# Retention stage: the seven-product (Winograd) projections for values and gates accumulate in PSUM, and the query projection moves to the same scheme

A Trainium2 kernel in Tile, reviewed for correctness before it was run.

## The reference

~~~python
import jax, jax.numpy as jnp
from jax import lax
import numpy as np
D_MODEL = 1024
BATCH = 1
SEQ = 512
DEPTH = 1
N_META = 16
CHUNK = 128
PAD = CHUNK - N_META
RET_HEADS = 4
RET_DK = D_MODEL // RET_HEADS
RET_DV = 2 * RET_DK
SB_HEADS = D_MODEL // 64
SB_DH = 64
D_FF = -(-8 * D_MODEL // (3 * 256)) * 256
ROPE_BASE = 10000.0
NORM_EPS = 1e-6
GN_EPS = 1e-5
PROJ_SPLIT = (
    RET_HEADS * RET_DK,
    RET_HEADS * RET_DK,
    RET_HEADS * RET_DV,
    RET_HEADS * RET_DV,
    SB_HEADS * SB_DH,
    SB_HEADS * SB_DH,
    SB_HEADS * SB_DH,
    D_MODEL,
    D_MODEL,
)
PROJ_WIDTH = sum(PROJ_SPLIT)
kernel_name = "hybrid_retention_stickbreaking_block"
def rmsnorm(x, g):
    xf = x.astype(jnp.float32)
    y = xf * lax.rsqrt(jnp.mean(xf * xf, axis=-1, keepdims=True) + NORM_EPS)
    return (y * g.astype(jnp.float32)).astype(x.dtype)
def rotary(x, pos):
    half = x.shape[-1] // 2
    inv = ROPE_BASE ** (-jnp.arange(half, dtype=jnp.float32) / half)
    ang = pos[:, None] * inv[None, :]
    cos, sin = jnp.cos(ang), jnp.sin(ang)
    x1, x2 = x[..., :half], x[..., half:]
    return jnp.concatenate([x1 * cos - x2 * sin, x1 * sin + x2 * cos], axis=-1)
def retention_chunkwise(q, k, v):
    B, H, Lp, dk = q.shape
    dv = v.shape[-1]
    n = Lp // CHUNK
    log_g = jnp.log1p(-(2.0 ** (-5.0 - jnp.arange(H, dtype=jnp.float32))))
    idx = jnp.arange(CHUNK, dtype=jnp.float32)
    diff = idx[:, None] - idx[None, :]
    decay = jnp.where(diff >= 0, jnp.exp(log_g[:, None, None] * jnp.maximum(diff, 0.0)), 0.0)
    zeta = jnp.exp(log_g[:, None] * (CHUNK - 1.0 - idx))[:, :, None]
    xi = jnp.exp(log_g[:, None] * (idx + 1.0))[:, :, None]
    g_chunk = jnp.exp(log_g * CHUNK)[:, None, None]
    qc = q.reshape(B, H, n, CHUNK, dk)
    kc = k.reshape(B, H, n, CHUNK, dk)
    vc = v.reshape(B, H, n, CHUNK, dv)
    scores = jnp.einsum('bhncd,bhnsd->bhncs', qc, kc) * decay[:, None]
    inner = jnp.einsum('bhncs,bhnse->bhnce', scores, vc)
    def step(state, inp):
        q_i, k_i, v_i = inp
        cross = jnp.einsum('bhcd,bhde->bhce', q_i, state) * xi
        state = g_chunk * state + jnp.einsum('bhsd,bhse->bhde', k_i, v_i * zeta)
        return state, cross
    s0 = jnp.zeros((B, H, dk, dv), jnp.float32)
    _, cross = lax.scan(step, s0, (qc.transpose(2, 0, 1, 3, 4), kc.transpose(2, 0, 1, 3, 4), vc.transpose(2, 0, 1, 3, 4)))
    out = inner + cross.transpose(1, 2, 0, 3, 4)
    return out.reshape(B, H, Lp, dv)
def head_groupnorm(y):
    mu = jnp.mean(y, axis=-1, keepdims=True)
    var = jnp.mean(jnp.square(y - mu), axis=-1, keepdims=True)
    return (y - mu) * lax.rsqrt(var + GN_EPS)
def stick_breaking(q, k, v):
    Lp, d = q.shape[2], q.shape[3]
    scale = d ** -0.5
    outs = []
    for i in range(Lp // CHUNK):
        lk = (i + 1) * CHUNK
        q_blk = q[:, :, i * CHUNK:lk]
        k_pre, v_pre = k[:, :, :lk], v[:, :, :lk]
        z = jnp.einsum('bhtd,bhsd->bhts', q_blk, k_pre) * scale
        t_pos = i * CHUNK + jnp.arange(CHUNK)
        s_pos = jnp.arange(lk)
        valid = (s_pos[None, :] < t_pos[:, None]) & (s_pos[None, :] >= PAD)
        log_not = jnp.where(valid, jax.nn.log_sigmoid(-z), 0.0)
        after = lax.cumsum(log_not, axis=3, reverse=True) - log_not
        a = jnp.where(valid, jnp.exp(jax.nn.log_sigmoid(z) + after), 0.0)
        outs.append(jnp.einsum('bhts,bhse->bhte', a, v_pre))
    return jnp.concatenate(outs, axis=2)
def hybrid_mixer(hn, w_in, w_ret_out, w_sb_out, w_out):
    B, L, _ = hn.shape
    dtype = hn.dtype
    proj = hn @ w_in
    rq, rk, rv, rg, sq, sk, sv, ga, gb = jnp.split(proj, list(np.cumsum(PROJ_SPLIT)[:-1]), axis=-1)
    def heads(t, h):
        t = t.reshape(B, L, h, -1).transpose(0, 2, 1, 3).astype(jnp.float32)
        return jnp.pad(t, ((0, 0), (0, 0), (PAD, 0), (0, 0)))
    def merge_heads(t):
        t = t[:, :, PAD:]
        return t.transpose(0, 2, 1, 3).reshape(B, L, -1)
    pos = jnp.arange(L + PAD, dtype=jnp.float32) - PAD
    q_r = rotary(heads(rq, RET_HEADS), pos) * (RET_DK ** -0.5)
    k_r = rotary(heads(rk, RET_HEADS), pos)
    y_ret = head_groupnorm(retention_chunkwise(q_r, k_r, heads(rv, RET_HEADS)))
    y_ret = (jax.nn.silu(rg.astype(jnp.float32)) * merge_heads(y_ret)).astype(dtype) @ w_ret_out
    y_sb = merge_heads(stick_breaking(heads(sq, SB_HEADS), heads(sk, SB_HEADS), heads(sv, SB_HEADS)))
    y_sb = y_sb.astype(dtype) @ w_sb_out
    merged = jax.nn.sigmoid(ga) * y_ret + jax.nn.sigmoid(gb) * y_sb
    return merged @ w_out
def swiglu(hn, w_ffn_in, w_ffn_out):
    a, b = jnp.split(hn @ w_ffn_in, 2, axis=-1)
    return (jax.nn.silu(a) * b) @ w_ffn_out
def setup_inputs(seed: int = 0) -> dict:
    key = jax.random.key(seed)
    ks = jax.random.split(key, 12)
    f32 = jnp.float32
    nrm = lambda k, shape, fan: jax.random.normal(k, shape, f32) * (fan ** -0.5)
    gain = lambda k: 1.0 + 0.02 * jax.random.normal(k, (DEPTH, D_MODEL), f32)
    return {
        "x": jax.random.normal(ks[0], (BATCH, SEQ, D_MODEL), f32),
        "meta_tokens": jax.random.normal(ks[1], (N_META, D_MODEL), f32),
        "w_in": nrm(ks[2], (DEPTH, D_MODEL, PROJ_WIDTH), D_MODEL),
        "w_ret_out": nrm(ks[3], (DEPTH, RET_HEADS * RET_DV, D_MODEL), RET_HEADS * RET_DV),
        "w_sb_out": nrm(ks[4], (DEPTH, SB_HEADS * SB_DH, D_MODEL), SB_HEADS * SB_DH),
        "w_out": nrm(ks[5], (DEPTH, D_MODEL, D_MODEL), D_MODEL),
        "w_ffn_in": nrm(ks[6], (DEPTH, D_MODEL, 2 * D_FF), D_MODEL),
        "w_ffn_out": nrm(ks[7], (DEPTH, D_FF, D_MODEL), D_FF),
        "norm_mix_pre": gain(ks[8]),
        "norm_mix_post": gain(ks[9]),
        "norm_ffn_pre": gain(ks[10]),
        "norm_ffn_post": gain(ks[11]),
    }
def reference(x, meta_tokens, w_in, w_ret_out, w_sb_out, w_out, w_ffn_in, w_ffn_out,
              norm_mix_pre, norm_mix_post, norm_ffn_pre, norm_ffn_post):
    B = x.shape[0]
    meta = jnp.broadcast_to(meta_tokens.astype(x.dtype)[None], (B, N_META, x.shape[-1]))
    h = jnp.concatenate([meta, x], axis=1)
    for l in range(DEPTH):
        mix = hybrid_mixer(rmsnorm(h, norm_mix_pre[l]), w_in[l], w_ret_out[l], w_sb_out[l], w_out[l])
        h = h + rmsnorm(mix, norm_mix_post[l])
        ff = swiglu(rmsnorm(h, norm_ffn_pre[l]), w_ffn_in[l], w_ffn_out[l])
        h = h + rmsnorm(ff, norm_ffn_post[l])
    return h[:, N_META:]
_drawn_inputs = setup_inputs
def setup_inputs(seed=0):
    import zlib
    import numpy as np
    out = dict(_drawn_inputs(seed))
    spreads = {}
    factors = {'norm_mix_post': 3.466, 'norm_ffn_pre': 3.518, 'norm_ffn_post': 4.904}
    for name, (base, spread) in spreads.items():
        noise = np.random.default_rng([zlib.crc32(name.encode()), seed]).standard_normal(out[name].shape)
        drawn = base * np.exp(spread * noise) if base else spread * noise
        out[name] = __import__('jax').numpy.asarray(drawn.astype(out[name].dtype))
    for name, factor in factors.items():
        out[name] = (out[name] * factor).astype(out[name].dtype)
    return out
~~~

## The kernel before

This version passed the check below.

Parts that the change does not touch are left out, as marked.

~~~python
from contextlib import ExitStack
import numpy as np
import concourse.bass as bass
import concourse.tile as tile
from concourse import mybir
from concourse.masks import make_identity
from concourse._compat import with_exitstack
F32 = mybir.dt.float32
F32R = mybir.dt.float32r
AF = mybir.ActivationFunctionType
ALU = mybir.AluOpType
PSUM = bass.MemoryType.PSUM
P = 128
NM = 16
T = 512
L = NM + T
NT = T // P
D = 1024
KD = D // P
RH, DK, DV = 4, 256, 512
SH, DH = 16, 64
FF = 2816
NF = FF // P
O_RQ, O_RK, O_RV, O_RG = 0, 1024, 2048, 4096
O_SQ, O_SK, O_SV, O_GA, O_GB = 6144, 7168, 8192, 9216, 10240
LS = "left"
RS = "right"
# ... lines 28 to 46 left out
):
# ... lines 48 to 51 left out
    ps_p = ctx.enter_context(tc.tile_pool(name="ps_p", bufs=2, space=PSUM))
    ps_b = ctx.enter_context(tc.tile_pool(name="ps_b", bufs=2, space=PSUM))
    ps_ac = ctx.enter_context(ExitStack())
    ps_a = ps_ac.enter_context(tc.tile_pool(name="ps_a", bufs=2, space=PSUM))
    third, turns_p = [], [0]
    def bank_p():
        turns_p[0] += 1
        pool = third[0] if third and turns_p[0] % 3 == 0 else ps_p
        return pool.tile([P, 512], F32, tag="p", name="pp")
    def bank_a():
        return ps_a.tile([P, 2, 512], F32, tag="a", name="pa")
    def bank_b():
        return ps_b.tile([P, 512], F32, tag="b", name="pb")
    cst = ctx.enter_context(tc.tile_pool(name="cst", bufs=1, side=LS, reuse_waits="tile"))
    wraw = ctx.enter_context(tc.tile_pool(name="wraw", bufs=4, side=LS, reuse_waits="tile"))
    wun = ctx.enter_context(tc.tile_pool(name="wun", bufs=5, side=LS, reuse_waits="tile"))
    ident = cst.tile([P, P], F32, name="ident")
    make_identity(nc, ident)
    nhalf = cst.tile([P, 1], F32, name="nhalf")
# ... lines 71 to 73 left out
    def keep(ins):
        return tc.keep_in_program_order(ins) if pinned[0] else ins
    def mm(*args, **kw):
        return keep(nc.tensor.matmul(*args, **kw))
    def turned(dst, src, idn):
        return keep(nc.tensor.transpose(dst, src, idn))
    def lo_of(lo, src, hi):
        return nc.vector.tensor_tensor(lo, src, hi.bitcast(F32), op=ALU.subtract)
    def split(hi, lo, src):
        ins = nc.scalar.activation(hi, src, AF.Copy)
        if split_in_order[0]:
            tc.keep_in_program_order(ins)
# ... lines 86 to 88 left out
    def stand_behind(ins, prev):
        if prev is not None:
            order = mybir.DependencyInfo(mybir.DependencyClass.NoSync, mybir.DependencyReason.DATA)
            tc.add_manual_dep(ins.ins, prev.ins.name, order, reason="turns")
    def raw_of(src):
        raw = wraw.tile([P, src.shape[0] // P, src.shape[1]], F32, tag="raw", name="raw")
        nc.sync.dma_start(raw, src.rearrange("(k p) c -> p k c", p=P))
        return raw
    def load_units(src, kn, cn, views, wun=wun):
        raws = [raw_of(src[ks * P : (ks + kl) * P, cs : cs + cl]) for ks, kl, cs, cl in views]
        res = []
        for raw, (ks, kl, cs, cl) in zip(raws, views):
            wh = wun.tile([P, kl, cl], F32R, tag="wh", name="wh")
            wl = wun.tile([P, kl, cl], F32R, tag="wl", name="wl")
            ins = split(wh, wl, raw)
            if turns:
                stand_behind(ins, turns.pop(0))
            res.append((wh, wl))
        return res
    def feat_units(src, kn=KD):
        cn = src.shape[1]
        return load_units(src, kn, cn, [(0, kn, c, P) for c in range(0, cn, P)])
    def feat_mm(dst, unit, xh, xl, kn=KD):
        wh, wl = unit
        for k in range(kn):
            mm(dst, wh[:, k, :], xh(k), start=(k == 0), stop=False)
            mm(dst, wh[:, k, :], xl(k), start=False, stop=False)
            mm(dst, wl[:, k, :], xh(k), start=False, stop=(k == kn - 1))
    def tok_mm(dst, units, xh, xl, first=True, last=True, k0=0):
        n = sum(u[0].shape[1] for u in units)
        i = 0
        for wh, wl in units:
            for kk in range(wh.shape[1]):
                k = k0 + i
                mm(dst, xh(k), wh[:, kk, :], start=(first and i == 0), stop=False)
                mm(dst, xh(k), wl[:, kk, :], start=False, stop=False)
                i += 1
                mm(dst, xl(k), wh[:, kk, :], start=False, stop=(last and i == n))
    def rstd_of(dst, ss, eps, scale, n=P):
        nc.vector.tensor_scalar(dst, ss, scale, eps, op0=ALU.mult, op1=ALU.add)
        nc.gpsimd.tensor_tensor(dst, dst, nhalf[:n], op=ALU.pow)
# ... lines 130 to 132 left out
    H, KH = T // 2, KD // 2
    class Tokens:
        def __init__(self, xT, xL, off):
            self.xT, self.xL, self.off, self.sums, self.owed = xT, xL, off, {}, {}
        def quarter(self, i, j):
            k, t = slice(KH * i, KH * (i + 1)), slice(self.off + H * j, self.off + H * (j + 1))
            return self.xT[:, k, t], self.xL[:, k, t]
        def room(self, pool):
            self.th = pool.tile([P, 4, KH, H], F32R, name="th", bufs=1)
            self.tl = pool.tile([P, 4, KH, H], F32R, name="tl", bufs=1)
            for n in range(4):
                self.sums[n + 1] = (self.th[:, n], self.tl[:, n])
        def row_steps(self, k, t, u):
            b11, b12, b21, b22 = [[v[:, k, :].bitcast(F32) for v in self.quarter(i, j)] for i in range(2) for j in range(2)]
            t1, t2, t3, t4 = [t[:, n, :] for n in range(4)]
            def op(d, p, q, o):
                tc.keep_in_program_order(nc.gpsimd.tensor_tensor(d, p, q, op=o))
            steps = []
            for d, p, q in ((t1, b12, b11), (t3, b22, b12)):
                steps += [(d, p[0], q[0], ALU.subtract), (u, p[1], q[1], ALU.subtract), (d, d, u, ALU.add)]
            for d, p, q in ((t2, b22, t1), (t4, b21, t2)):
                steps += [(d, p[0], q, ALU.subtract), (d, d, p[1], ALU.add)]
            for s in steps:
                yield op(*s)
            nc.scalar.activation(self.th[:, :, k, :], t, AF.Copy)
            self.owed[k] = lambda: lo_of(self.tl[:, :, k, :], t, self.th[:, :, k, :])
        def operand(self, name):
            h, l = self.quarter(int(name[1]) - 1, int(name[2]) - 1) if name[0] == "b" else self.sums[int(name[1])]
            return (lambda k: h[:, k, :]), (lambda k: l[:, k, :])
    PRODUCTS = [("a11", "b11"), ("a12", "b21"), ("s2", "t2"), ("s3", "t3"), ("s1", "t1"), ("s4", "b22"), ("a22", "t4")]
    def wun_split(v):
        wh = wun.tile([P, v.shape[1], v.shape[2]], F32R, tag="wh", name="wh")
        wl = wun.tile([P, v.shape[1], v.shape[2]], F32R, tag="wl", name="wl")
        split(wh, wl, v)
        return wh, wl
    def feat_quarters(src, sums, pin=False):
        raw1, raw2 = raw_of(src[:, 0:P]), raw_of(src[:, P:])
        A11, A12 = raw1[:, 0:KH, :], raw1[:, KH:KD, :]
        A21, A22 = raw2[:, 0:KH, :], raw2[:, KH:KD, :]
        x = sums.tile([P, KD, P], F32, tag="st", name="st")
        y = sums.tile([P, KD, P], F32, tag="st", name="st")
        S1, S2, S3, S4 = y[:, 0:KH, :], x[:, 0:KH, :], x[:, KH:KD, :], y[:, KH:KD, :]
        for d, p, q, op in ((S1, A21, A22, ALU.add), (S2, S1, A11, ALU.subtract), (S3, A11, A21, ALU.subtract), (S4, A12, S2, ALU.subtract)):
            ins = nc.gpsimd.tensor_tensor(d, p, q, op=op)
            if pin:
                tc.keep_in_program_order(ins)
        f, g = slice(0, KH), slice(KH, KD)
        a, b, c, d = wun_split(raw1), wun_split(x), wun_split(y), wun_split(A22)
        cut = lambda u, k: (u[0][:, k, :], u[1][:, k, :])
        return dict(a11=cut(a, f), a12=cut(a, g), s2=cut(b, f), s3=cut(b, g), s1=cut(c, f), s4=cut(c, g), a22=d)
    def tok_quarters(src, sums=None):
        half = src.shape[0] // 2
        A11, A21, A22, A12 = [raw_of(src[half * i : half * (i + 1), 256 * c : 256 * (c + 1)]) for i, c in ((0, 0), (0, 1), (1, 1), (1, 0))]
        u = {}
        u["a11"] = wun_split(A11)
        u["a12"] = wun_split(A12)
        if sums is None:
            u["a22"] = wun_split(A22)
            nc.gpsimd.tensor_tensor(A22, A21, A22, op=ALU.add)
            nc.gpsimd.tensor_tensor(A21, A11, A21, op=ALU.subtract)
            nc.gpsimd.tensor_tensor(A11, A22, A11, op=ALU.subtract)
            nc.gpsimd.tensor_tensor(A12, A12, A11, op=ALU.subtract)
            u["s2"], u["s3"], u["s1"], u["s4"] = [wun_split(a) for a in (A11, A21, A22, A12)]
            return u
        x = sums.tile([P, KH, 256], F32, tag="st", name="st")
        y = sums.tile([P, KH, 256], F32, tag="st", name="st")
        for d, p, q, op in ((y, A11, A21, ALU.subtract), (A21, A21, A22, ALU.add), (x, A21, A11, ALU.subtract), (A12, A12, x, ALU.subtract)):
            for k in range(0, KH, 2):
                nc.gpsimd.tensor_tensor(d[:, k : k + 2], p[:, k : k + 2], q[:, k : k + 2], op=op)
        u["s2"], u["s3"], u["s1"] = wun_split(x), wun_split(y), wun_split(A21)
        u["s4"], u["a22"] = wun_split(A12), wun_split(A22)
        return u
    def seven(product, bank1, bank2, ub, after=lambda n: None):
        n = ub.shape[-1]
        p1 = bank1()
        product(0, p1)
        nc.scalar.activation(ub[:, 1, :], p1, AF.Copy)
        p = bank2()
        product(1, p[:, 0, :])
        after(1)
        product(2, p[:, 1, :])
        nc.vector.tensor_tensor(ub[:, 0:2, :], p, ub[:, 1:2, :].to_broadcast([P, 2, n]), op=ALU.add)
        p = bank1()
        product(3, p)
        nc.vector.tensor_tensor(ub[:, 2, :], p, ub[:, 1, :], op=ALU.add)
        p = bank1()
        product(4, p)
        nc.vector.tensor_tensor(ub[:, 1:4:2, :], p.rearrange("p (o n) -> p o n", o=1).to_broadcast([P, 2, n]), ub[:, 1:3, :], op=ALU.add)
        p = bank2()
        product(5, p[:, 0, :])
        product(6, p[:, 1, :])
        after(6)
        nc.vector.tensor_tensor(ub[:, 1:3, :], p, ub[:, 1:3, :], op=ALU.add)
    def feat_seven(u, tok, ub):
        def product(n, dst):
            a, b = PRODUCTS[n]
            feat_mm(dst, u[a], *tok.operand(b), KH)
        one = iter([bank_p, bank_p, lambda: bank_a()[:, 0, :]])
        seven(product, lambda: next(one)()[:, :H], lambda: bank_b().rearrange("p (a b) -> p a b", a=2), ub)
    def tok_seven(u, tok, ub, **kw):
        def product(n, dst):
            a, b = PRODUCTS[n]
            xh, xl = tok.operand(b)
            wh, wl = u[a]
            for s in range(2):
                ts_ = slice(s * P, (s + 1) * P)
                tok_mm(dst[:, s * 256 : (s + 1) * 256], [(wh, wl)], lambda k: xh(k)[:, ts_], lambda k: xl(k)[:, ts_])
        one = iter([bank_p, bank_p, bank_b])
        seven(product, lambda: next(one)(), bank_a, ub, **kw)
    hpool = ctx.enter_context(ExitStack())
    hn = hpool.enter_context(tc.tile_pool(name="hn", bufs=1, side=LS, reuse_waits="tile"))
    hT = hn.tile([P, KD, L], F32R, name="hT")
    hL = hn.tile([P, KD, L], F32R, name="hL")
    xm = hn.tile([P, KD, 48], F32R, name="xm")
    def xtok(k):
        return hT[:, k, NM:]
    def ltok(k):
        return hL[:, k, NM:]
    def meta_mm(dst, units):
        i = 0
        n = sum(u[0].shape[1] for u in units)
        for wh, wl in units:
            for kk in range(wh.shape[1]):
                mm(dst, xm[:, i, :], wh[:, kk, :], start=(i == 0), stop=False)
                i += 1
                mm(dst, xm[:, i - 1, :], wl[:, kk, :], start=False, stop=(i == n))
    NGE = 3
    spill = ctx.enter_context(tc.tile_pool(name="spill", bufs=1, space=bass.MemoryType.DRAM))
    mS_d = spill.tile([P, KD, T], F32, name="mS_d")
    gb_d = spill.tile([P, KD, T], F32, name="gb_d")
    ga_d = spill.tile([P, NGE, T], F32, name="ga_d")
    tpc = ExitStack()
    tpool = tpc.enter_context(tc.tile_pool(name="tpool", bufs=1, side=LS, reuse_waits="tile"))
    tokens = Tokens(hT, hL, NM)
    tokens.room(tpool)
    s2y = ExitStack()
    ypool = s2y.enter_context(tc.tile_pool(name="ypool", bufs=1, side=RS, reuse_waits="tile"))
    ysb = ypool.tile([P, KD, T], F32, name="ysb")
    class Work:
        def __init__(self):
            self.items, self.cur, self.units = [], None, {}
        def add(self, load, steps):
            self.items.append((load, steps))
        def step(self):
            while True:
                if self.cur is None:
                    if not self.items:
# ... lines 280 to 293 left out
    def merge(main, work, cols):
# ... lines 295 to 297 left out
        for w, fn in pieces:
            fn()
            owed += cols * w / total
            while owed > 0:
# ... lines 302 to 304 left out
                owed -= n
    def feat_steps(dst, unit, xh, xl, kn=KD):
        wh, wl = unit
        for k in range(kn):
# ... lines 309 to 311 left out
            yield 3 * xh(k).shape[-1]
    def tok_steps(dst, units, xh, xl):
        n = sum(u[0].shape[1] for u in units)
        k = 0
# ... lines 316 to 322 left out
    with tc.tile_pool(name="s2", bufs=2, side=RS, reuse_waits="tile") as s2:
        for t, n, b in (("vs", 256, 1), ("mg", P, 1), ("mx", P, 1), ("vt", NT * 4 * P, 2), ("go", T, 2), ("am", T, 1)):
            s2.tile([P, n], F32, tag=t, name=t, bufs=b)
        for j in range(NT):
            if j % 2:
                s2.tile([P, 2 * NM + (2 * j + 1) * P], F32, tag=f"sp{j // 2}", name="sp", bufs=2)
            for t in ("ah", "al"):
                s2.tile([P, T - j * P], F32, tag=f"{t}{j}", name=t, bufs=1 + (j > 1))
        mask = s2.tile([P, L], F32, name="mask", bufs=1)
        nc.gpsimd.memset(mask, 0.0)
        nc.gpsimd.tensor_copy(mask[:, T - P + NM :], ident)
        vms = [s2.tile([P, 4, P], F32R, name=f"vm{i}", bufs=1) for i in range(2)]
        for vm in vms:
            nc.gpsimd.memset(vm.bitcast(F32), 0.0)
        xmd = s2.tile([P, KD, 64], F32R, name="xmd", bufs=1)
        NS = 3
        sms = []
        for i in range(NS):
            t = s2.tile([P, L + 2], F32, name=f"sm{i}", bufs=1)
            nc.gpsimd.memset(t[:, L : L + 2], 0.0)
            sms.append(t)
        both = s2.tile([P, T], F32R, tag="am", name="am", bufs=1)
# ... lines 345 to 347 left out
        class Values:
            def __init__(self, c):
                self.c = c
            def load(self):
                c = self.c
                src = w_in[:, O_SV + 256 * c : O_SV + 256 * (c + 1)]
                self.vt = vts[c] = s2.tile([P, NT, 4, P], F32R, tag="vt", name="vt")
                self.units = load_units(src, KD, 256, [(0, 4, 0, 256), (4, 4, 0, 256)])
            def begin(self):
                c = self.c
                src = w_in[:, O_SV + 256 * c : O_SV + 256 * (c + 1)]
                self.vt = vts[c] = s2.tile([P, NT, 4, P], F32R, tag="vt", name="vt")
                self.raws = [raw_of(src[4 * P * i : 4 * P * (i + 1), :]) for i in range(2)]
                self.units = []
            def take(self, i):
                raw = self.raws[i]
                u = [wun.tile([P, 4, 256], F32R, tag=n, name=n) for n in ("wh", "wl")]
# ... lines 365 to 375 left out
            def tail(self, bank=bank_p):
# ... lines 377 to 384 left out
                vs = s2.tile([32, 256], F32, tag="vs", name="vs", bufs=1)
# ... lines 386 to 389 left out
                for i in range(2):
                    v = vm[32 * i : 32 * (i + 1)]
                    split(v[:, i::2, 0:DH], v[:, i::2, DH:], vv[:, i::2, :])
            def first(self):
                return (self.load, lambda _: self.part((0, 1)))
            def second(self):
# ... lines 396 to 399 left out
        kl0 = s2.tile([P, 2, 264], F32R, name="kl0", bufs=1)
        nc.gpsimd.memset(kl0[64:128].bitcast(F32), 0.0)
        kl1s = [s2.tile([P, 2, 264], F32R, name=f"kl1{i}", bufs=1) for i in range(2)]
# ... lines 403 to 406 left out
        def qk_work(work, p, bank=bank_p, what="qk"):
            def q_load():
                return feat_units(w_in[:, O_SQ + P * p : O_SQ + P * (p + 1)])
            def q_steps(us):
                ps = bank()
                yield from feat_steps(ps, us[0], xtok, ltok)
                qa = s2.tile([P, T], F32R, tag="qa", name="qa")
                qb = s2.tile([P, T], F32R, tag="qb", name="qb")
# ... lines 415 to 421 left out
            def k_steps(us):
                ka = s2.tile([P, 2, 264], F32R, tag="ka", name="ka", bufs=1)
                kb = s2.tile([P, 2, 264], F32R, tag="kb", name="kb")
# ... lines 425 to 441 left out
        def gate_tile():
            if s3_pool:
                return s3_pool[0].tile([P, 2, T], F32, tag="gb", name="go", bufs=2)[:, 0]
            return s2.tile([P, T], F32, tag="go", name="go", bufs=2)
# ... lines 446 to 456 left out
        def score(p, hd, i):
# ... lines 458 to 472 left out
            if i % 2:
                two_sp[0] = s2.tile([P, 2 * n - P], F32, tag=f"sp{i // 2}", name="sp", bufs=2)
# ... lines 475 to 483 left out
        def split_meta(att):
            g = s2.tile([P, NT, 32], F32R, tag="mg", name="mg", bufs=1)
# ... lines 486 to 491 left out
        def turn_meta(hd, g):
            x = s2.tile([P, NT, 32], F32, tag="mx", name="x", bufs=1)
# ... lines 494 to 497 left out
        def turn(j, att):
# ... lines 499 to 502 left out
            ah = s2.tile([P, w], F32R, tag=f"ah{j}", name="ah", bufs=1 + (j > 1))
            al = s2.tile([P, w], F32R, tag=f"al{j}", name="al", bufs=1 + (j > 1))
# ... lines 505 to 517 left out
        NPAIR = SH // 2
# ... lines 519 to 538 left out
        grow = s2.tile([KD, P], F32, tag="mg", name="grow", bufs=1)
        gcol = s2.tile([P, KD], F32, name="gcol", bufs=1)
# ... lines 541 to 548 left out
        def norm(i):
# ... lines 550 to 552 left out
            ss = rss[i] = cst.tile([P, 1], F32, name=f"ss{i}")
            if i == 0:
                so = cst.tile([P, 1], F32, name="so")
                jv = s2.tile([P, 512], F32, tag="qb", name="jv")
# ... lines 557 to 566 left out
        def innorm(i):
# ... lines 568 to 570 left out
            for j in range(2):
                hx = s2.tile([P, 512], F32, tag="qb", name="hx")
# ... lines 573 to 579 left out
        def first_tile(v):
# ... lines 581 to 584 left out
            for j in range(2):
                hx = s2.tile([P, 512], F32, tag="qb", name="hx")
# ... lines 587 to 606 left out
        zeros = s2.tile([P, T], F32R, tag="qa", name="zeros")
# ... lines 608 to 648 left out
        ps_x = ps_ac.enter_context(tc.tile_pool(name="ps_x", bufs=3, space=PSUM))
        third.append(ps_ac.enter_context(tc.tile_pool(name="ps_q", bufs=1, space=PSUM)))
        def bank_x():
            return ps_x.tile([P, 512], F32, tag="x", name="px")
        FILL = [["b1", "b2"], ["b3"], ["v", "b4"], ["v"], ["v", "b5"], ["v"], ["b6", "b7"], ["a0", "a1"]]
        LATE = ["a2"]
# ... lines 655 to 695 left out
    with tc.tile_pool(name="s3", bufs=1, side=RS, reuse_waits="tile") as s3:
        s3.tile([P, 2, T], F32, tag="gb", name="gb", bufs=2)
        def all_rows():
            for k in range(KH):
                t = s3.tile([P, 4, H], F32, tag="ts", name="ts", bufs=2)
                yield from tokens.row_steps(k, t, s3.tile([P, H], F32, tag="tu", name="tu", bufs=2))
        token_sums = all_rows()
        yh = s3.tile([P, KD, T], F32R, name="yh")
        yl = s3.tile([P, KD, T], F32R, name="yl")
# ... lines 705 to 712 left out
        ps_a = ps_ac.enter_context(tc.tile_pool(name="ps_a", bufs=2, space=PSUM))
        pinned[0] = False
        for f in range(0, KD, 2):
            if f:
                us = feat_units(w_sb_out[:, P * f : P * (f + 2)])
            gb = s3.tile([P, 2, T], F32, tag="gb", name="gb", bufs=2)
            nc.sync.dma_start(gb, gb_d[:, f : f + 2, :])
            for e in range(2):
                ps = bank_p()
                feat_mm(ps, us[e], lambda k: yh[:, k, :], lambda k: yl[:, k, :])
                nc.vector.tensor_tensor(gb[:, e, :], ps, gb[:, e, :], op=ALU.mult)
                for _ in range(6):
                    next(token_sums, None)
                if f + e in (2, 4, 6, 7):
                    tc.keep_in_program_order(tokens.owed.pop(min(tokens.owed))())
            nc.sync.dma_start(mS_d[:, f : f + 2, :], gb)
            split_in_order[0] = f == 0
    s2y.close()
    s4c = ExitStack()
    RT = 3
    s4 = s4c.enter_context(tc.tile_pool(name="s4", bufs=2, side=RS, reuse_waits="tile"))
    s4.tile([P, L], F32R, tag="qk", name="qk", bufs=8)
    cosT = s4.tile([P, L], F32, name="cosT", bufs=1)
    sinT = s4.tile([P, L], F32, name="sinT", bufs=1)
    nc.scalar.dma_start(cosT, rot[0])
    nc.scalar.dma_start(sinT, rot[1])
    xm2 = s4.tile([P, KH, 48], F32R, name="xm2", bufs=1)
    nc.vector.memset(xm2[:, :, 16:32].bitcast(F32), 0.0)
    rvm = s4.tile([80, DV], F32R, name="rvm", bufs=1)
    nc.vector.memset(rvm.bitcast(F32), 0.0)
    smt = s4.tile([80, T], F32R, name="smt", bufs=1)
    nc.vector.memset(smt.bitcast(F32), 0.0)
    for j in range(NT):
        for n in ("sh", "sl"):
            s4.tile([P, T - j * P], F32R, tag=f"{n}{j}", name=n, bufs=1)
    s4.tile([P, L], F32, tag="dec", name="dec", bufs=1)
    s4.tile([P, 4, 512], F32, tag="ub", name="ub", bufs=1)
    s4.tile([P, NT, DV], F32, tag="g", name="g", bufs=1)
    acc = s4.tile([P, KD, T], F32, name="acc", bufs=1)
    for n in ("vh", "vl"):
        s4.tile([P, NT, DV], F32R, tag=n, name=n, bufs=1)
    s4.tile([P, KH, 256], F32, tag="st", name="st")
    xd = s4.tile([P, L], F32, tag="rt", name="xd", bufs=RT)[:, : 2 * KH * NM].rearrange("p (a b c) -> p a b c", a=2, b=KH)
    for i, t in enumerate((hT, hL)):
        nc.vector.tensor_tensor(xd[:, i], t[:, KH:KD, 0:NM].bitcast(F32), t[:, 0:KH, 0:NM].bitcast(F32), op=ALU.subtract)
    nc.vector.tensor_tensor(xd[:, 0], xd[:, 0], xd[:, 1], op=ALU.add)
    split(xm2[:, :, 0:16], xm2[:, :, 32:48], xd[:, 0])
    def tok_units(src, wun=wun):
        us = []
        kt = src.shape[0] // P
        for k in range(0, kt, 4):
            kn = min(4, kt - k)
            us += load_units(src[k * P : (k + kn) * P, :], kn, 512, [(q, 2, 0, 512) for q in range(0, kn, 2)], wun)
        return us
    def rv_proj(h):
        u = tok_quarters(w_in[:, O_RV + DV * h : O_RV + DV * (h + 1)], s4 if h else None)
        ub = s4.tile([P, 4, 512], F32, tag="ub", name="ub", bufs=1)
        vs = s4.tile([P, L], F32, tag="rt", name="vs", bufs=RT)[:NM, :DV]
        def meta_part(n):
            c = 0 if n == 1 else 1
            ps, cs = bank_b()[:48, :256], slice(256 * c, 256 * (c + 1))
            ws = ((xm[:, 0:KH], u["a11"]), (xm[:, KH:KD], u["a12"])) if c == 0 else ((xm[:, 0:KH], u["s1"]), (xm2, u["a22"]))
            for i, (m, w) in enumerate(ws):
                for k in range(KH):
                    for j in range(2):
                        mm(ps, m[:, k, :], w[j][:, k, :], start=(i + j + k == 0), stop=(i == 1 and j == 1 and k == KH - 1))
            nc.scalar.activation(vs[:, cs], ps[32:48], AF.Copy)
            nc.vector.tensor_tensor(vs[:, cs], ps[0:16], vs[:, cs], op=ALU.add)
        tok_seven(u, tokens, ub, after=meta_part)
        vh = s4.tile([P, NT, DV], F32R, tag="vh", name="vh", bufs=1)
        vl = s4.tile([P, NT, DV], F32R, tag="vl", name="vl", bufs=1)
        for q in range(4):
            c, t = q // 2, q % 2
            dst = lambda v: v[:, 2 * t : 2 * t + 2, 256 * c : 256 * (c + 1)]
            split(dst(vh), dst(vl), ub[:, q, :].rearrange("p (a b) -> p a b", a=2))
        split(rvm[0:16, :], rvm[64:80, :], vs)
        nc.scalar.activation(rvm[32:48, :], rvm[0:16, :].bitcast(F32), AF.Copy)
        return [(vh[:, j, :], vl[:, j, :]) for j in range(NT)]
    def rotate(x1, x2, c, s, shp, hl):
        def tmp():
            t = s4.tile([P, L], F32, tag="rt", name="rt", bufs=RT)
            return shp(t)
        t1, t2 = tmp(), tmp()
        nc.vector.tensor_tensor(t1, x1, c, op=ALU.mult)
        nc.vector.tensor_tensor(t2, x2, s, op=ALU.mult)
        nc.vector.tensor_tensor(t1, t1, t2, op=ALU.subtract)
        split(*hl[0], t1)
        t3, t4 = tmp(), tmp()
        nc.vector.tensor_tensor(t3, x1, s, op=ALU.mult)
        nc.vector.tensor_tensor(t4, x2, c, op=ALU.mult)
        nc.vector.tensor_tensor(t3, t3, t4, op=ALU.add)
        split(*hl[1], t3)
    def qk_tile():
        return s4.tile([P, L], F32R, tag="qk", name="qk", bufs=8)
    def ret_qk(h):
        uq = feat_units(w_in[:, O_RQ + DK * h : O_RQ + DK * (h + 1)])
        pq = bank_a()
        for e in range(2):
            feat_mm(pq[:, e, :], uq[e], xtok, ltok)
        q = [(qk_tile(), qk_tile()) for _ in range(2)]
        idf = lambda t: t[:, :T]
        rotate(pq[:, 0, :], pq[:, 1, :], cosT[:, NM:], sinT[:, NM:], idf, [(a[:, :T], b[:, :T]) for a, b in q])
        uk = feat_units(w_in[:, O_RK + DK * h : O_RK + DK * (h + 1)])
        pks = []
        for e in range(2):
            pk = bank_a()
            for i in range(2):
                cs = slice(264 * i, 264 * (i + 1))
                feat_mm(pk[:, i, :264], uk[e], lambda k: hT[:, k, cs], lambda k: hL[:, k, cs])
            pks.append(pk[:, :, :264])
        k = [(qk_tile(), qk_tile()) for _ in range(2)]
        two = lambda t: t.rearrange("p (a b) -> p a b", a=2)
        rotate(pks[0], pks[1], two(cosT), two(sinT), two, [(two(a), two(b)) for a, b in k])
        return q, k
    def ret_scores(h, q, k):
        st = []
        dec = s4.tile([P, L], F32, tag="dec", name="dec", bufs=1)
        nc.sync.dma_start(dec, decay[h])
        pb = bank_b()
        n = 0
        for e in range(2):
            for a, b in ((0, 0), (0, 1), (1, 0)):
                mm(pb[:NM], k[e][a][:, 0:NM], q[e][b][:, :T], start=(n == 0), stop=(n == 5))
                n += 1
        tmm = s4.tile([P, T], F32, tag="rt", name="tm", bufs=RT)
        nc.vector.tensor_tensor(tmm[:NM], pb[:NM], dec[0:NM, NM:], op=ALU.mult)
        tms = {}
        for j in range(NT):
            if j == 2:
                split(smt[0:16, :], smt[32:48, :], tmm[:NM])
                nc.scalar.activation(smt[64:80, :], smt[0:16, :].bitcast(F32), AF.Copy)
            w = T - j * P
            pb = bank_b()
            n = 0
            for e in range(2):
                for a, b in ((0, 0), (0, 1), (1, 0)):
                    mm(pb[:, :w], k[e][a][:, NM + j * P : NM + (j + 1) * P], q[e][b][:, j * P : T], start=(n == 0), stop=(n == 5))
                    n += 1
            if j < 3:
                tm = s4.tile([P, T], F32, tag="rt", name="tm", bufs=RT)
                tms[j] = tm[:, :w]
            if j == 1:
                tms[3] = tm[:, w : w + P]
            nc.vector.tensor_tensor(tms[j], pb[:, :w], dec[:, :w], op=ALU.mult)
        for j in range(NT):
            w = T - j * P
            sh = s4.tile([P, w], F32R, tag=f"sh{j}", name="sh", bufs=1)
            sl = s4.tile([P, w], F32R, tag=f"sl{j}", name="sl", bufs=1)
            split(sh, sl, tms[j])
            st.append((sh, sl))
        return st
    def ret_pv(h, st, vts, us, gts):
        for i in range(NT):
            y = bank_b() if i else bank_a()[:, 0, :]
            mm(y, smt[:, i * P : (i + 1) * P], rvm, start=True, stop=False)
            for j in range(i + 1):
                cs = slice((i - j) * P, (i - j + 1) * P)
                sh, sl = st[j]
                vh, vl = vts[j]
                mm(y, sh[:, cs], vh, start=False, stop=False)
                mm(y, sh[:, cs], vl, start=False, stop=False)
                mm(y, sl[:, cs], vh, start=False, stop=(j == i))
            stt = s4.tile([P, 6], F32, tag="bn", name="bn")
            nc.vector.bn_stats(stt, y)
            mv = s4.tile([P, 2], F32, tag="mv", name="mv")
            nc.vector.bn_aggr(mv, stt)
            rs = s4.tile([P, 1], F32, tag="rs", name="rs")
            rstd_of(rs, mv[:, 1:2], 1e-5, 1.0)
            yn = s4.tile([P, DV], F32, tag="rt", name="yn", bufs=RT)
            nc.vector.tensor_scalar(yn, y, mv[:, 0:1], rs, op0=ALU.subtract, op1=ALU.mult)
            nc.vector.tensor_tensor(gts[i], yn, gts[i], op=ALU.mult)
    def ret_gate(u):
        ub = s4.tile([P, 4, 512], F32, tag="ub", name="ub", bufs=1)
        tok_seven(u, tokens, ub)
        g = s4.tile([P, NT, DV], F32, tag="g", name="g", bufs=1)
        for q in range(4):
            c, t = q // 2, q % 2
            dst = g[:, 2 * t : 2 * t + 2, 256 * c : 256 * (c + 1)]
            nc.scalar.activation(dst, ub[:, q, :].rearrange("p (a b) -> p a b", a=2), AF.Silu)
        return [g[:, i, :] for i in range(NT)]
    def ret_T(gts):
        yT = []
        for e in range(4):
            pt = bank_b()
            for i in range(NT):
                turned(pt[:, i * P : (i + 1) * P], gts[i][:, e * P : (e + 1) * P], ident)
            a, b = qk_tile(), qk_tile()
            split(a[:, :T], b[:, :T], pt)
            yT.append((a[:, :T], b[:, :T]))
        return yT
    def ret_out(h, yT, done):
        for c in range(2):
            src = w_ret_out[DV * h : DV * (h + 1), 512 * c : 512 * (c + 1)]
            us = load_units(src, 4, 512, [(0, 4, 0, 256), (0, 4, 256, 256)])
            for f in range(4 * c, 4 * c + 4):
                wh, wl = us[(f % 4) // 2]
                fs = slice((f % 2) * P, (f % 2 + 1) * P)
                ps = bank_p()
                feat_mm(ps, (wh[:, :, fs], wl[:, :, fs]), lambda k: yT[k][0], lambda k: yT[k][1], 4)
                done(f, ps)
    def first(f, ps):
        nc.scalar.activation(acc[:, f, :], ps, AF.Copy)
    def add(f, ps):
        nc.vector.tensor_tensor(acc[:, f, :], ps, acc[:, f, :], op=ALU.add)
    vts = rv_proj(0)
    for h in range(RH):
        q, k = ret_qk(h)
        us = tok_quarters(w_in[:, O_RG + DV * h : O_RG + DV * (h + 1)], s4)
        st = ret_scores(h, q, k)
        gts = ret_gate(us)
        ret_pv(h, st, vts, us, gts)
        yT = ret_T(gts)
        if h + 1 < RH:
            vts = rv_proj(h + 1)
            ret_out(h, yT, first if h == 0 else add)
        else:
            gall = [s4.tile([P, 4, T], F32, tag=t, name="ga", bufs=1) for t in ("vh", "vl")]
            ga = [gall[f // 4][:, f % 4, :] for f in range(KD)]
            base = []
            for f in range(0, KD, 2):
                mb = s4.tile([P, 2, T], F32, tag="st", name="mb")
# ... lines 934 to 947 left out
            def merge(f, ps):
                t = s4.tile([P, L], F32, tag="rt", name="mg", bufs=RT)[:, :T]
# ... lines 950 to 955 left out
    s6 = ctx.enter_context(tc.tile_pool(name="s6", bufs=1, side=RS, reuse_waits="tile"))
    h2 = s6.tile([P, NT, D], F32, name="h2")
    s6c = ExitStack()
    sst = s6c.enter_context(tc.tile_pool(name="sst", bufs=2, side=RS, reuse_waits="tile"))
    n2 = s6c.enter_context(tc.tile_pool(name="n2", bufs=1, side=RS, reuse_waits="tile"))
    nT = n2.tile([P, KD, T], F32R, name="nT")
    nL = n2.tile([P, KD, T], F32R, name="nL")
    with tc.tile_pool(name="s6w", bufs=4, side=RS, reuse_waits="tile") as s6w, tc.tile_pool(
        name="s6t", bufs=2, side=RS, reuse_waits="tile"
    ) as s6t:
        gpost = s6t.tile([P, D], F32, name="gpost", bufs=1)
        gffn = s6t.tile([P, D], F32, name="gffn", bufs=1)
# ... lines 968 to 972 left out
        def col(name):
            return s6t.tile([P, 1], F32, tag=name, name=name, bufs=4)
        st = {}
        def out_half(i, c):
            t0 = NM + i * P
            if c == 0:
                st[i] = (s6t.tile([P, D], F32, tag="mix", name="mix", bufs=4), [col("sc0"), col("sc1")])
# ... lines 980 to 983 left out
            sq = s6t.tile([P, 512], F32, tag="sq", name="sq")
            nc.scalar.activation(sq, ps, AF.Square, scale=D**-0.5, accum_out=sc[c])
            nc.vector.tensor_tensor(mix[:, cs], ps, gpost[:, cs], op=ALU.mult)
        def norms(i):
# ... lines 988 to 991 left out
            for c in range(2):
                cs = slice(512 * c, 512 * (c + 1))
                nc.vector.scalar_tensor_tensor(h2[:, i, cs], mix[:, cs], rs, h2[:, i, cs], op0=ALU.mult, op1=ALU.add)
                sq = s6t.tile([P, 512], F32, tag="sq", name="sq")
# ... lines 996 to 1030 left out
        tn = ctx.enter_context(tc.tile_pool(name="tn", bufs=1, side=LS, reuse_waits="tile"))
# ... lines 1032 to 1043 left out
    gp = ctx.enter_context(tc.tile_pool(name="gp", bufs=1, side=LS, reuse_waits="tile"))
    NPF, REST = NF // 2, 4
    gt = gp.tile([P, NPF, 4, H], F32, name="gt")
    gs = {}
    def gate_split(f):
        gs[f] = [gp.tile([P, T], F32R, tag=n, name=n, bufs=REST + 2) for n in ("gh", "gl")]
        split(*gs[f], gt[:, f // 2, 2 * (f % 2) : 2 * (f % 2) + 2, :].rearrange("p t n -> p (t n)"))
    with tc.tile_pool(name="s7", bufs=2, side=RS, reuse_waits="tile") as s7:
        for f2 in range(NPF):
            if f2 == 0:
                for e in range(2):
                    f = 2 * f2 + e
                    ps = early[f]
                    s = s7.tile([P, T], F32, tag="ub", name="s")
# ... lines 1058 to 1061 left out
            qa, qb = [s7.tile([P, 4, H], F32, tag="ub", name="ub") for _ in range(2)]
# ... lines 1063 to 1068 left out
    ps_c = ctx.enter_context(tc.tile_pool(name="ps_c", bufs=4, space=PSUM))
    def bank_c():
        return ps_c.tile([P, 512], F32, tag="c", name="pc")
    with tc.tile_pool(name="s8", bufs=2, side=RS, reuse_waits="tile") as s8:
        gfin = s8.tile([P, D], F32, name="gfin", bufs=1)
        nc.scalar.dma_start(gfin, g_ffn_post.to_broadcast([P, D]))
        banks = [(f(), f()) for f in (bank_p, bank_b, bank_c, bank_c)]
        def col(name):
            return s8.tile([P, 1], F32, tag=name, name=name, bufs=NT)
        def rows(f2):
            raws = [raw_of(w_ffn_out[f * P : (f + 1) * P, :]) for f in (2 * f2, 2 * f2 + 1)]
            res = []
            for e in range(2):
                gate_split(2 * f2 + e)
                wh = wun.tile([P, D], F32R, tag="wh", name="wh")
                wl = wun.tile([P, D], F32R, tag="wl", name="wl")
# ... lines 1085 to 1087 left out
        ws = {}
        def product(i, c, f):
            ts_, cs, dst = slice(i * P, (i + 1) * P), slice(512 * c, 512 * (c + 1)), banks[i][c]
            (wh, wl), (gh, gl) = ws[f], gs[f]
# ... lines 1092 to 1102 left out
        for i in range(NT):
            sc, fo = [col("sc0"), col("sc1")], s8.tile([P, D], F32, tag="fo", name="fo")
            for c in range(2):
# ... lines 1106 to 1108 left out
                sq = s8.tile([P, 512], F32, tag="sq", name="sq")
# ... lines 1110 to 1119 left out
_INS = [
# ... lines 1121 to 1123 left out
_OUTS = [((1, T, D), "float32")]
# ... lines 1125 to 1134 left out
def kernel(**inputs):
# ... lines 1136 to 1143 left out
    for name, a in given:
        arrays[f"in_{name}_dram"] = a
        args.append(nc.dram_tensor(f"in_{name}_dram", a.shape, _mybir.dt.from_np(a.dtype), kind="ExternalInput").ap())
    for i, (shape, dtype) in enumerate(_OUTS):
        dt = _mybir.dt.from_np(np.dtype(dtype))
        args.append(nc.dram_tensor(f"out_{i}_dram", shape, dt, kind="ExternalOutput").ap())
# ... lines 1150 to 1154 left out
~~~

## The change

The value and gate projections keep the Winograd partial sums U2, U3 and C21 in one open PSUM bank and P5+P3 in another, so fewer vector additions are needed and the staging tile shrinks from four quarters to three. Each finished quarter goes straight to its consumer through a `done` callback. The query projection replaces two full products with the seven half-size ones in `feat_chain`, running the first key projection beside the tail of the chain. The weight units are split in the order in which the new chains consume them, except `a22` in the first branch of `tok_quarters`, which is split before `A22` is overwritten.

~~~diff
--- before.py
+++ after.py
@@ -107,24 +107,24 @@
         return res
     def feat_units(src, kn=KD):
         cn = src.shape[1]
         return load_units(src, kn, cn, [(0, kn, c, P) for c in range(0, cn, P)])
-    def feat_mm(dst, unit, xh, xl, kn=KD):
+    def feat_mm(dst, unit, xh, xl, kn=KD, first=True, **kw):
         wh, wl = unit
         for k in range(kn):
-            mm(dst, wh[:, k, :], xh(k), start=(k == 0), stop=False)
-            mm(dst, wh[:, k, :], xl(k), start=False, stop=False)
-            mm(dst, wl[:, k, :], xh(k), start=False, stop=(k == kn - 1))
-    def tok_mm(dst, units, xh, xl, first=True, last=True, k0=0):
+            mm(dst, wh[:, k, :], xh(k), start=(first and k == 0), stop=False, **kw)
+            mm(dst, wh[:, k, :], xl(k), start=False, stop=False, **kw)
+            mm(dst, wl[:, k, :], xh(k), start=False, stop=(k == kn - 1), **kw)
+    def tok_mm(dst, units, xh, xl, first=True, last=True, k0=0, **kw):
         n = sum(u[0].shape[1] for u in units)
         i = 0
         for wh, wl in units:
             for kk in range(wh.shape[1]):
                 k = k0 + i
-                mm(dst, xh(k), wh[:, kk, :], start=(first and i == 0), stop=False)
-                mm(dst, xh(k), wl[:, kk, :], start=False, stop=False)
+                mm(dst, xh(k), wh[:, kk, :], start=(first and i == 0), stop=False, **kw)
+                mm(dst, xh(k), wl[:, kk, :], start=False, stop=False, **kw)
                 i += 1
-                mm(dst, xl(k), wh[:, kk, :], start=False, stop=(last and i == n))
+                mm(dst, xl(k), wh[:, kk, :], start=False, stop=(last and i == n), **kw)
     def rstd_of(dst, ss, eps, scale, n=P):
         nc.vector.tensor_scalar(dst, ss, scale, eps, op0=ALU.mult, op1=ALU.add)
         nc.gpsimd.tensor_tensor(dst, dst, nhalf[:n], op=ALU.pow)
     def rstd_of_two(dst, parts):
@@ -176,9 +176,9 @@
             ins = nc.gpsimd.tensor_tensor(d, p, q, op=op)
             if pin:
                 tc.keep_in_program_order(ins)
         f, g = slice(0, KH), slice(KH, KD)
-        a, b, c, d = wun_split(raw1), wun_split(x), wun_split(y), wun_split(A22)
+        a, c, b, d = wun_split(raw1), wun_split(y), wun_split(x), wun_split(A22)
         cut = lambda u, k: (u[0][:, k, :], u[1][:, k, :])
         return dict(a11=cut(a, f), a12=cut(a, g), s2=cut(b, f), s3=cut(b, g), s1=cut(c, f), s4=cut(c, g), a22=d)
     def tok_quarters(src, sums=None):
         half = src.shape[0] // 2
@@ -191,16 +191,16 @@
             nc.gpsimd.tensor_tensor(A22, A21, A22, op=ALU.add)
             nc.gpsimd.tensor_tensor(A21, A11, A21, op=ALU.subtract)
             nc.gpsimd.tensor_tensor(A11, A22, A11, op=ALU.subtract)
             nc.gpsimd.tensor_tensor(A12, A12, A11, op=ALU.subtract)
-            u["s2"], u["s3"], u["s1"], u["s4"] = [wun_split(a) for a in (A11, A21, A22, A12)]
+            u["s2"], u["s1"], u["s3"], u["s4"] = [wun_split(a) for a in (A11, A22, A21, A12)]
             return u
         x = sums.tile([P, KH, 256], F32, tag="st", name="st")
         y = sums.tile([P, KH, 256], F32, tag="st", name="st")
         for d, p, q, op in ((y, A11, A21, ALU.subtract), (A21, A21, A22, ALU.add), (x, A21, A11, ALU.subtract), (A12, A12, x, ALU.subtract)):
             for k in range(0, KH, 2):
                 nc.gpsimd.tensor_tensor(d[:, k : k + 2], p[:, k : k + 2], q[:, k : k + 2], op=op)
-        u["s2"], u["s3"], u["s1"] = wun_split(x), wun_split(y), wun_split(A21)
+        u["s2"], u["s1"], u["s3"] = wun_split(x), wun_split(A21), wun_split(y)
         u["s4"], u["a22"] = wun_split(A12), wun_split(A22)
         return u
     def seven(product, bank1, bank2, ub, after=lambda n: None):
         n = ub.shape[-1]
@@ -228,18 +228,66 @@
             a, b = PRODUCTS[n]
             feat_mm(dst, u[a], *tok.operand(b), KH)
         one = iter([bank_p, bank_p, lambda: bank_a()[:, 0, :]])
         seven(product, lambda: next(one)()[:, :H], lambda: bank_b().rearrange("p (a b) -> p a b", a=2), ub)
-    def tok_seven(u, tok, ub, **kw):
-        def product(n, dst):
-            a, b = PRODUCTS[n]
+    def tok_seven(u, tok, ub, done, after=lambda n: None):
+        def product(name, dst, more=False, last=False):
+            a, b = name
             xh, xl = tok.operand(b)
-            wh, wl = u[a]
             for s in range(2):
                 ts_ = slice(s * P, (s + 1) * P)
-                tok_mm(dst[:, s * 256 : (s + 1) * 256], [(wh, wl)], lambda k: xh(k)[:, ts_], lambda k: xl(k)[:, ts_])
-        one = iter([bank_p, bank_p, bank_b])
-        seven(product, lambda: next(one)(), bank_a, ub, **kw)
+                tok_mm(dst[:, s * 256 : (s + 1) * 256], [u[a]], lambda k: xh(k)[:, ts_], lambda k: xl(k)[:, ts_], first=not more and s == 0, last=True, skip_group_check=True)
+        def add(d, p):
+            nc.vector.tensor_tensor(d, p, d, op=ALU.add)
+        q11, q12, q22 = [ub[:, i, :] for i in range(3)]
+        pa = bank_a()[:, 0, :]
+        product(("a11", "b11"), pa)
+        nc.scalar.activation(q11, pa, AF.Copy)
+        pc = bank_p()
+        product(("a12", "b21"), pc, last=True)
+        after(1)
+        add(q11, pc)
+        done(0, 0, q11)
+        product(("s2", "t2"), pa, True)
+        nc.scalar.activation(q12, pa, AF.Copy)
+        pb = bank_p()
+        product(("s1", "t1"), pb)
+        nc.scalar.activation(q22, pb, AF.Copy)
+        product(("s3", "t3"), pa, True)
+        add(q22, pa)
+        done(1, 1, q22)
+        product(("s4", "b22"), pb, True, True)
+        add(q12, pb)
+        done(0, 1, q12)
+        product(("a22", "t4"), pa, True, True)
+        after(6)
+        done(1, 0, pa)
+    def feat_chain(u, tok, q, beside):
+        banks = {}
+        def product(name, bank, more=False):
+            a, b = name
+            feat_mm(banks[bank], u[a], *tok.operand(b), KH, first=not more, skip_group_check=True)
+        def add(d, p):
+            nc.vector.tensor_tensor(d, p, d, op=ALU.add)
+        (q11, q12), (q21, q22) = [[q[:, e, H * t : H * (t + 1)] for t in range(2)] for e in range(2)]
+        banks["a"] = bank_a()[:, 0, :H]
+        product(("a11", "b11"), "a")
+        nc.scalar.activation(q11, banks["a"], AF.Copy)
+        banks["b"] = bank_p()[:, :H]
+        product(("s1", "t1"), "b")
+        nc.scalar.activation(q22, banks["b"], AF.Copy)
+        banks["c"] = bank_p()[:, :H]
+        product(("a12", "b21"), "c")
+        add(q11, banks["c"])
+        product(("s2", "t2"), "a", True)
+        nc.scalar.activation(q12, banks["a"], AF.Copy)
+        product(("s4", "b22"), "b", True)
+        add(q12, banks["b"])
+        product(("s3", "t3"), "a", True)
+        add(q22, banks["a"])
+        beside()
+        product(("a22", "t4"), "a", True)
+        nc.scalar.activation(q21, banks["a"], AF.Copy)
     hpool = ctx.enter_context(ExitStack())
     hn = hpool.enter_context(tc.tile_pool(name="hn", bufs=1, side=LS, reuse_waits="tile"))
     hT = hn.tile([P, KD, L], F32R, name="hT")
     hL = hn.tile([P, KD, L], F32R, name="hL")
@@ -745,9 +793,9 @@
     for j in range(NT):
         for n in ("sh", "sl"):
             s4.tile([P, T - j * P], F32R, tag=f"{n}{j}", name=n, bufs=1)
     s4.tile([P, L], F32, tag="dec", name="dec", bufs=1)
-    s4.tile([P, 4, 512], F32, tag="ub", name="ub", bufs=1)
+    s4.tile([P, 3, 512], F32, tag="ub", name="ub", bufs=1)
     s4.tile([P, NT, DV], F32, tag="g", name="g", bufs=1)
     acc = s4.tile([P, KD, T], F32, name="acc", bufs=1)
     for n in ("vh", "vl"):
         s4.tile([P, NT, DV], F32R, tag=n, name=n, bufs=1)
@@ -765,9 +813,9 @@
             us += load_units(src[k * P : (k + kn) * P, :], kn, 512, [(q, 2, 0, 512) for q in range(0, kn, 2)], wun)
         return us
     def rv_proj(h):
         u = tok_quarters(w_in[:, O_RV + DV * h : O_RV + DV * (h + 1)], s4 if h else None)
-        ub = s4.tile([P, 4, 512], F32, tag="ub", name="ub", bufs=1)
+        ub = s4.tile([P, 3, 512], F32, tag="ub", name="ub", bufs=1)
         vs = s4.tile([P, L], F32, tag="rt", name="vs", bufs=RT)[:NM, :DV]
         def meta_part(n):
             c = 0 if n == 1 else 1
             ps, cs = bank_b()[:48, :256], slice(256 * c, 256 * (c + 1))
@@ -777,15 +825,14 @@
                     for j in range(2):
                         mm(ps, m[:, k, :], w[j][:, k, :], start=(i + j + k == 0), stop=(i == 1 and j == 1 and k == KH - 1))
             nc.scalar.activation(vs[:, cs], ps[32:48], AF.Copy)
             nc.vector.tensor_tensor(vs[:, cs], ps[0:16], vs[:, cs], op=ALU.add)
-        tok_seven(u, tokens, ub, after=meta_part)
         vh = s4.tile([P, NT, DV], F32R, tag="vh", name="vh", bufs=1)
         vl = s4.tile([P, NT, DV], F32R, tag="vl", name="vl", bufs=1)
-        for q in range(4):
-            c, t = q // 2, q % 2
-            dst = lambda v: v[:, 2 * t : 2 * t + 2, 256 * c : 256 * (c + 1)]
-            split(dst(vh), dst(vl), ub[:, q, :].rearrange("p (a b) -> p a b", a=2))
+        def done(c, t, v):
+            dst = lambda o: o[:, 2 * t : 2 * t + 2, 256 * c : 256 * (c + 1)]
+            split(dst(vh), dst(vl), v.rearrange("p (a b) -> p a b", a=2))
+        tok_seven(u, tokens, ub, done, after=meta_part)
         split(rvm[0:16, :], rvm[64:80, :], vs)
         nc.scalar.activation(rvm[32:48, :], rvm[0:16, :].bitcast(F32), AF.Copy)
         return [(vh[:, j, :], vl[:, j, :]) for j in range(NT)]
     def rotate(x1, x2, c, s, shp, hl):
@@ -804,23 +851,23 @@
         split(*hl[1], t3)
     def qk_tile():
         return s4.tile([P, L], F32R, tag="qk", name="qk", bufs=8)
     def ret_qk(h):
-        uq = feat_units(w_in[:, O_RQ + DK * h : O_RQ + DK * (h + 1)])
-        pq = bank_a()
-        for e in range(2):
-            feat_mm(pq[:, e, :], uq[e], xtok, ltok)
+        uq = feat_quarters(w_in[:, O_RQ + DK * h : O_RQ + DK * (h + 1)], s4)
+        uk = feat_units(w_in[:, O_RK + DK * h : O_RK + DK * (h + 1)])
+        pks = []
+        def keys(e):
+            pk = bank_a()
+            pks.append(pk[:, :, :264])
+            for i in range(2):
+                cs = slice(264 * i, 264 * (i + 1))
+                feat_mm(pk[:, i, :264], uk[e], lambda k: hT[:, k, cs], lambda k: hL[:, k, cs])
+        pq = s4.tile([P, 3, 512], F32, tag="ub", name="ub", bufs=1)
+        feat_chain(uq, tokens, pq, lambda: keys(0))
         q = [(qk_tile(), qk_tile()) for _ in range(2)]
         idf = lambda t: t[:, :T]
         rotate(pq[:, 0, :], pq[:, 1, :], cosT[:, NM:], sinT[:, NM:], idf, [(a[:, :T], b[:, :T]) for a, b in q])
-        uk = feat_units(w_in[:, O_RK + DK * h : O_RK + DK * (h + 1)])
-        pks = []
-        for e in range(2):
-            pk = bank_a()
-            for i in range(2):
-                cs = slice(264 * i, 264 * (i + 1))
-                feat_mm(pk[:, i, :264], uk[e], lambda k: hT[:, k, cs], lambda k: hL[:, k, cs])
-            pks.append(pk[:, :, :264])
+        keys(1)
         k = [(qk_tile(), qk_tile()) for _ in range(2)]
         two = lambda t: t.rearrange("p (a b) -> p a b", a=2)
         rotate(pks[0], pks[1], two(cosT), two(sinT), two, [(two(a), two(b)) for a, b in k])
         return q, k
@@ -881,15 +928,14 @@
             yn = s4.tile([P, DV], F32, tag="rt", name="yn", bufs=RT)
             nc.vector.tensor_scalar(yn, y, mv[:, 0:1], rs, op0=ALU.subtract, op1=ALU.mult)
             nc.vector.tensor_tensor(gts[i], yn, gts[i], op=ALU.mult)
     def ret_gate(u):
-        ub = s4.tile([P, 4, 512], F32, tag="ub", name="ub", bufs=1)
-        tok_seven(u, tokens, ub)
+        ub = s4.tile([P, 3, 512], F32, tag="ub", name="ub", bufs=1)
         g = s4.tile([P, NT, DV], F32, tag="g", name="g", bufs=1)
-        for q in range(4):
-            c, t = q // 2, q % 2
+        def done(c, t, v):
             dst = g[:, 2 * t : 2 * t + 2, 256 * c : 256 * (c + 1)]
-            nc.scalar.activation(dst, ub[:, q, :].rearrange("p (a b) -> p a b", a=2), AF.Silu)
+            nc.scalar.activation(dst, v.rearrange("p (a b) -> p a b", a=2), AF.Silu)
+        tok_seven(u, tokens, ub, done)
         return [g[:, i, :] for i in range(NT)]
     def ret_T(gts):
         yT = []
         for e in range(4):
~~~

## The check

The check is the build for the chip, then a run in the instruction-level simulator with its race detector on. The run must end, and the outputs must be finite and agree with the reference within bounds. The ways it can end:

A. it passes
B. a data race: two accesses to the same memory (SBUF, PSUM or DRAM) that nothing orders, a PSUM bank conflict among them
C. a semaphore race: a wait that different increments can meet, or an increment or clear that is not ordered with a wait and can change what the wait sees
D. deadlock or hang: instructions wait on each other for ever, whether the build finds the cycle, the simulator stops, or the run times out
E. NaN or inf turns up in an output or on the way
F. wrong values: finite, but they differ from the reference by more than the check allows
G. a read of memory that was never written or still holds another tile's data, or an access out of bounds
H. the build refuses the kernel: no space, an operand or instruction that the hardware rules do not allow, or a check of the builder such as low-precision accumulation
I. the chip stops the program with an error

## The review, before the run

**Algebra.** With t4 = b21 − t2, the quarters are C11 = P1+P2, C12 = U2+P5+P3, C21 = U3+P4 and C22 = U3+P5, where U2 = P1+P6 and U3 = U2+P7.
- In `tok_seven`, `pa` holds P1, then U2, U3 and C21. `pb` holds P5, then P5+P3.
- `q12` is copied at U2 and later gets `pb`. `q22` is copied at P5 and gets `pa` at U3. All four quarters are right.
- `done(0,1)`, `done(1,0)` and `done(1,1)` match the old `c, t = q // 2, q % 2` over [C11, C12, C21, C22].
- `feat_chain` computes the same sums. Its views `q[:, e, H * t : H * (t + 1)]` put feature half e and token half t where `rotate` reads them. `Tokens` has offset NM, as `xtok` does.

**Unit names after reordering.** In `feat_quarters`, `a, c, b, d` takes y into c (s1, s4) and x into b (s2, s3), as the dict expects. In `tok_quarters`, A22 is s1 and A21 is s3 in the first branch. A21 is s1 and y is s3 in the second.

**Written bits: the place deserving the least trust.** Both token halves share one 2 KiB bank, and `first=not more and s == 0` starts only the first.
- The Trainium skill's PSUM page says a start clears the bits of the whole bank on the quadrants written. The s=1 half therefore finds clear bits and overwrites.
- Later products with `more` find set bits in both halves and add.
- This needs s=1 to stay behind the s=0 start although the columns are disjoint and `pinned[0]` is False. Same-bank accesses within one tensor are serialised by the dependency tracker, so it does.
- Reads between products follow a stop, since `last=True` is always passed. `skip_group_check=True` covers resuming without a start.

**Engine ordering on a live bank.** `nc.scalar.activation(q12, pa, AF.Copy)` comes between two products into `pa`. The read waits for the earlier product and the next product waits for the read, because all of them go through one tracked tile. For the values, the final `done(1, 0, pa)` reads PSUM on ScalarE and then VectorE, for the gate on ScalarE alone, with a single PSUM input per instruction.

**PSUM slots.** The pools use 2 + 2 + 4 = 8 banks.
- `ps_a` (two slots) sees chain `pa`, keys(0), keys(1). keys(0) holds its slot until the key rotation, and keys(1) takes the slot of `pa`, freed by the `q21` copy. That copy waits for `("a22", "t4")`, whose operands come before the chain in the code.
- `ps_p` (two slots) serves `pc` and `pb`, or chain banks b and c. Both are released by additions that need no third slot.
- Within `tok_seven`, `bank_b` is left to `meta_part`.

**Weight slots (five).**
- The query takes a, c, b, d and uk0. uk1 waits for a, freed by the a12 product.
- The gate's first five units wait for c, b, d, uk0 and uk1, all used before the gate. Its s4 and a22 wait for its own a11 and a12.
- For values, `meta_part(1)` releases a11 and a12 before s3 or s4 is needed. s1 and a22 stay until `after(6)`. In the first branch a22, s2 and s1 remain while s3 and s4 reuse the other two slots.
- No cycle appears. `feat_seven` also works with the new order, since all four of a set's units fit.

**Other buffers.**
- `ub` has one slot, used in turn by values, `pq` and gate. `pq[:, 2]` is neither written nor read.
- `st` has two slots. [P, 8, 128] and [P, 4, 256] are both 4 KiB, and x and y are released by their splits.
- `wraw` needs two raws for the query and two for the keys, so four fit.
- `vh` and `vl` are now written earlier, but `ret_pv` of the previous head precedes them in the code.
- SBUF use falls by 2 KiB per partition.

**Shapes and dtypes.** Query products are 128×128 by 128×256. GpSimd touches only SBUF. In `feat_mm` and `tok_mm` the new arguments are keywords or follow `kn`, so their visible old calls keep their meaning.

**Numerics.** Queries gain Winograd rounding, but with the same three-product high/low split already used for values and gates. Accumulation stays fp32. The extra error should be near fp32 rounding.

**Chances:** A 0.87, B 0.01, C 0.01, D 0.04, E 0.01, F 0.02, G 0.01, H 0.03, I 0.00.

Forecast: A

## The result

The version passed the check. It also gave the right result on a Trainium2 chip.

## Which parts matter

Each of these was run through the same check:

- the change without its part at lines 749 to 769 (from `s4.tile([P, 4, 512], F32, tag="ub", name="ub", bufs=1)`) of the kernel before: passed the check

## Why

**One start for two halves of a bank.** In `tok_seven`, each product fills columns 0:256 and 256:512 of one 2 KiB bank. The call passes `first=not more and s == 0`, so only the first matmul of the s=0 half starts a group.
- The Trainium skill's PSUM page says that a start clears the written bits of the whole bank on the quadrants it writes, and leaves the data alone. Here all 128 partitions are written, so the s=1 half finds clear bits and overwrites.
- Products with `more` issue no start, find set bits in both halves, and add. `pa` thus passes from P1 to P1+P6, then U3, then C21. `pb` passes from P5 to P5+P3.
- The small slip would be `first=not more`, a start in each half of a product that opens a bank. The s=1 start would clear the bits of the s=0 half. The next product would then overwrite P1 there, and half the tokens would lose a term. Not run.
- The halves have disjoint columns, and `pinned[0]` is False by this stage, so the explicit program-order pin is off. The order of s=0's start before s=1 rests on dependencies being tracked per bank within a tile.

**Reading a bank that will be written again.** `nc.scalar.activation(q12, pa, AF.Copy)` and `add(q22, pa)` read `pa` between products.
- Each read depends on the matmuls before it, and the next product into `pa` must wait for the read. Everything goes through one tracked tile.
- If `q12` were copied after the `("s3", "t3")` product, it would hold U3 instead of U2. The result would be finite but wrong. Not run.

**The identities.** `row_steps` forms t4 as b21 − t2, so P4 is added, and `product(("a22", "t4"), pa, True, True)` can finish C21 in place. With the opposite sign, the last product could not simply be accumulated. The unit reorderings keep name and data together: `a, c, b, d` receives `raw1`, `y`, `x`, `A22`, and the dict still cuts s1 and s4 from c.

**Slots.** In `ret_qk`, the chain's `banks["a"]` and the tile of `keys(0)` fill both `ps_a` slots. `keys(1)` comes later in the code and takes the slot that the `q21` copy frees. That copy waits for `("a22", "t4")`, whose operands come before the chain in the code. The query and key units number six against five `wun` slots. The sixth waits for the unit cut into a11 and a12, whose last product needs nothing from the sixth.

**The smaller `ub`.** `tok_seven` uses planes 0 to 2 and `pq` only planes 0 and 1. Plane 2 of `pq` is never written and never read. With the part at lines 749 to 769 left out, the reservation and `rv_proj` keep four planes while `ret_qk` and `ret_gate` ask for three. That version passed too, so the two widths can share one tag and the four-to-three plane change in those two places is not needed for correctness.

**What is not settled.** The left-out run touches only the size of `ub`. No run isolates the single start, the reorderings, or `skip_group_check=True`. The effect of that flag is not shown beyond the kernel being accepted with it. That the unit reorderings are needed for correctness is not shown either. By reading, the visible slot counts do not require them.

## On a chip

The chip run gave the right result, so for that run nothing is left open about the values. A simulator pass alone would have left open whether silicon clears and keeps the written bits as modelled across two halves of a bank and across reads between products; the Trainium skill's PSUM page reports the clearing and keeping of the bits as measured on trn2, and states that hardware allows a synchronised read of a partial sum in the middle of a group. How the run times of the two versions compare is not shown.

## The review in hindsight

The forecast was right. The deciding step was the paragraph on written bits: it took `first=not more and s == 0`, applied the whole-bank clear, and followed the bits through the `more` products. It then asked what keeps the s=1 half behind the s=0 start when pinning is off. The algebra check, which found that t4 carries the sign that lets P4 accumulate, closed the main route to wrong values.

The slot counts for `ps_a`, `ps_p` and the five `wun` slots were worked with code order and real numbers, which justified a low chance for D. The claim that SBUF use falls by 2 KiB per partition follows from 512 fp32 values per plane, and the left-out run shows that the saving was not needed to fit.

One remark was thinner than the rest. "`skip_group_check=True` covers resuming without a start" states what the flag does, although no printed line defines it. The pass is consistent with it but does not prove it.

## What to carry to other kernels

When several products are chained in one PSUM bank, list every start in that bank, not only those of one output region. A start clears the bits of the whole bank on the quadrants written, so check that no second start falls on those quadrants while a partial sum there is still to be added to, and that the chain's start comes before its other matmuls in the bank. For each read between products, name the partial sum that the bank holds at that point, and check that the next write is ordered behind the read. When a staging tile shrinks, find the highest plane that any user of its tag touches.
